# A change to a kernel

A Trainium2 kernel in raw Bass. Each change is traced through the code before it is run; then its result is given, and at the end why.

## The inputs

From the reference program:

~~~python
D_MODEL = 1024
BATCH = 1
SEQ = 512
DEPTH = 2
N_MIXERS = 3
EXPAND = 2
D_INNER = EXPAND * D_MODEL
GLA_HEADS = 4
GLA_DK = D_MODEL // GLA_HEADS
GLA_DV = D_INNER // GLA_HEADS
GLA_RANK = 16
GLA_GATE_NORM = 16.0
GLA_CHUNK = 64
DSA_HEADS = 16
DSA_HEAD_DIM = D_INNER // DSA_HEADS
IDX_HEADS = 8
IDX_DIM = 64
TOPK_MAX = 256
Q_BLOCK = 128
ATTN_SCALE = DSA_HEAD_DIM ** -0.5
INDEX_SCALE = (IDX_HEADS ** -0.5) * (IDX_DIM ** -0.5)
CONV_WIDTH = 31
ROPE_THETA = 500000.0
DSA_ROT_DIM = DSA_HEAD_DIM // 4
IDX_ROT_DIM = IDX_DIM // 4
PLE_DIM = 256
ALPHA = (2 * DEPTH) ** 0.25
BETA = (8 * DEPTH) ** -0.25
NORM_EPS = 1e-5
GLA_IN = 2 * GLA_HEADS * GLA_DK + 2 * D_INNER + GLA_RANK
DSA_IN = 2 * D_INNER + 2 * DSA_HEAD_DIM + IDX_HEADS * IDX_DIM + IDX_DIM + IDX_HEADS
CONV_IN = 3 * D_INNER
DEPTH_2 = 1
N_GROUPS = 5
HEAD_DIM = 64
GROUP_HEADS = 4
GROUP_W = GROUP_HEADS * HEAD_DIM
MIX_W = N_GROUPS * GROUP_W
N_MEM = 256
CHUNK = 128
CONV_K = 4
RWKV_DECAY_RANK = 16
EPS = 1e-6
def setup_inputs(seed=0):
    out = dict(first_inputs(seed))
    for name, value in second_inputs(seed + 1).items():
        if name != "x":
            out[name + "_2"] = value
    return out
def setup_inputs(seed=0):
    import zlib
    import numpy as np
    out = dict(_drawn_inputs(seed))
    spreads = {}
    factors = {'gla_b_a': 5.111,
     'gla_gn_g': 8.0,
     'sgu_norm_g_2': 24.543,
     'sgu_b_2': 11.357,
     'fox_q_g_2': 8.0,
     'fox_k_g_2': 8.0,
     'mlstm_conv_b_2': 24.234,
     'mlstm_i_b_2': 64.0,
     'mlstm_f_b_2': 39.76,
     'rwkv_w2_2': 7.352,
     'rwkv_a0_2': 6.832,
     'rwkv_k_k_2': 200.0,
     'rwkv_k_a_2': 3.127,
     'rwkv_ln_g_2': 9.198,
     'mem_norm_g_2': 8.0,
     'mem_q_g_2': 8.0,
     'mem_k_g_2': 8.0,
     'mlstm_out_g_2': 6.084}
    for name, (base, spread) in spreads.items():
        noise = np.random.default_rng([zlib.crc32(name.encode()), seed]).standard_normal(out[name].shape)
        drawn = base * np.exp(spread * noise) if base else spread * noise
        out[name] = jnp.asarray(drawn.astype(out[name].dtype))
    for name, factor in factors.items():
        out[name] = (out[name] * factor).astype(out[name].dtype)
    return out
~~~

## The kernel

This version passes the check below. Parts that the changes do not touch are left out, as marked.

~~~python
from contextlib import ExitStack
import numpy as np
import concourse.bass as bass
from concourse import mybir
from concourse.alu_op_type import AluOpType as ALU
F32 = mybir.dt.float32
F32R = mybir.dt.float32r
I32 = mybir.dt.int32
U32 = mybir.dt.uint32
ACT = mybir.ActivationFunctionType
AX = mybir.AxisListType.X
P = 128
T = 512
NT = T // P
D = 1024
KD = D // P
# ... lines 17 to 21 left out
RING = 2
# ... lines 23 to 26 left out
GLA_HEADS, GLA_DK, GLA_DV, GLA_RANK, GLA_CHUNK, GATE_NORM = 4, 256, 512, 16, 64, 16.0
NCH = T // GLA_CHUNK
# ... lines 29 to 32 left out
        self.past = {}
# ... lines 34 to 49 left out
    def add(self, name, n):
        self.count[name] += n
        return n
# ... lines 53 to 59 left out
class Program:
# ... lines 61 to 63 left out
        self.sem = Semaphores(nc, self.ctx)
# ... lines 65 to 78 left out
        self.chunks = []
# ... lines 80 to 83 left out
    def add_chunk(self, w, ranges, row=0, split=True, most=D):
        rows = min(most, w.shape[0] - row)
        sources, at = [], 0
# ... lines 87 to 90 left out
    def add_sources(self, sources, k, cols, split=True):
# ... lines 92 to 97 left out
    def add_rows(self, w, tiles, a, b):
        sources, at = [], 0
# ... lines 100 to 113 left out
    def release(self, name):
        self.chunk_used.append((self.sem[name], self.sem.count[name]))
# ... lines 116 to 151 left out
    def chunk(self, pe, n):
        _, k, cols, split, landed = self.chunks[n]
        if split is None:
            pe.wait_ge(self.w_landed[n % RING], landed)
            return self.slot(self.w_ring, n % RING, k, cols)
        pe.wait_ge(self.w_low_made, split + 1)
        return [self.slot(w, split % RING, k, cols) for w in (self.w_high, self.w_low)]
    def product(self, out, lhs, rhs, first=True, last=True, check=True):
        return self.nc.tensor.matmul(out, lhs, rhs, start=first, stop=last, skip_group_check=not check)
# ... lines 161 to 167 left out
    sem, past, add = g.sem, g.sem.past, g.sem.add
# ... lines 169 to 177 left out
def to_feature_major_act(g, act, seen, dst, nk, n, banks, scale=None):
    sem, past, add = g.sem, g.sem.past, g.sem.add
# ... lines 180 to 183 left out
def to_feature_major_dve(g, dve, seen, dst, nk, n, banks, scale=None):
    sem, past, add = g.sem, g.sem.past, g.sem.add
# ... lines 186 to 193 left out
def columns(parts, k, cols=slice(None)):
    return [part[:, k, cols] for part in parts]
def split_feature_major_pe(g, pe, before, src, nk, nt, banks, ks=None):
    sem, past, add = g.sem, g.sem.past, g.sem.add
# ... lines 198 to 204 left out
def split_feature_major_act(g, act, before, dst, nk, banks, scale=None, ks=None):
    sem, past, add = g.sem, g.sem.past, g.sem.add
# ... lines 207 to 210 left out
def split_feature_major_dve(g, dve, before, dst, nk, banks, scale=None, ks=None):
    sem, past, add = g.sem, g.sem.past, g.sem.add
# ... lines 213 to 217 left out
def phase_load(g):
    nc, t, ps = g.nc, g.t, g.ps
    NFQ = HALF + IDX_HALF
    sem, past, count, add = g.sem, g.sem.past, g.sem.count, g.sem.add
# ... lines 222 to 225 left out
    with ExitStack() as stack:
# ... lines 227 to 234 left out
        both = g.sb(stack, "both", [P, 2, NT, NFQ])
# ... lines 236 to 239 left out
        if block:
# ... lines 241 to 264 left out
            def _(dve):
                nc.vector.memset(vec_rows[:], 0.0).then_inc(sem[vecs_cleared], add(vecs_cleared, 1))
                step = "rope_step"
# ... lines 268 to 302 left out
                    nc.vector.tensor_tensor(out[:], m[:], g.same64[:], ALU.mult).then_inc(sem["masks64"], add("masks64", 1))
# ... lines 304 to 318 left out
                dve.wait_ge(sem["masks64"], past["masks64"] + 2)
# ... lines 320 to 344 left out
            def _(pool):
# ... lines 346 to 354 left out
                for part, high, done in ((slice(0, KD // 2), (sem["first_high"], past["first_high"] + 1), sem["first_low"]), (slice(KD // 2, KD), (g.w_high_made, 1), g.w_low_made)):
                    pool.wait_ge(*high)
                    nc.gpsimd.tensor_tensor(g.slot(g.w_low, 0, k, cols)[:, part], g.slot(g.w_ring, 0, k, cols)[:, part],
                                            g.slot(g.w_high, 0, k, cols)[:, part].bitcast(F32), ALU.subtract).then_inc(done, 1)
# ... lines 359 to 361 left out
                for i, mask in enumerate(g.levelT + [g.level1]):
                    m = 2 ** i if i < len(g.levelT) else 1
                    n = P // (2 * m)
                    view = mask[:].rearrange("p (b x) -> p b x", x=2 * m)
                    up = 0 if i < len(g.levelT) else 1
                    for a, (base, cm, pattern) in enumerate(((-up * m, 1, [[-2 * m, n], [0, 2 * m]]), (up * m + m - 1, -1, [[2 * m, n], [0, 2 * m]]),
                                                            ((up - 1) * m, 0, [[0, n], [1 - 2 * up, 2 * m]]))):
# ... lines 369 to 374 stand in the diff
    g.tables_copied = sem["tables_copied"], count["tables_copied"]
    g.cols_made = made_cols
    g.sem.end_phase(barrier=False)
def phase_gla(g, mix_a, mix_b, gT, first):
    nc, t = g.nc, g.t
    sem, past, count, add = g.sem, g.sem.past, g.sem.count, g.sem.add
    NF = GLA_HEADS * GLA_DK // P
    DT = GLA_DK // P
    C = GLA_CHUNK
    AHEAD = NT - 1
    with ExitStack() as stack:
# ... lines 386 to 402 left out
        sq = qT[:, 0, :]
# ... lines 404 to 409 left out
        ps = g.ps
# ... lines 411 to 428 left out
        if block:
            @block.tensor
            def _(pe):
# ... lines 432 to 499 left out
                def outputs(h):
# ... lines 501 to 640 left out
            def _(dve):
# ... lines 642 to 689 left out
                for f in range(NF):
                    n = NF + f
                    step = to_end[:, f % 2, :]
# ... lines 693 to 735 left out
    g.sem.end_phase(barrier=False)
def turn_token_tile_pe(g, pe, seen, src, j, banks):
    sem, past, add = g.sem, g.sem.past, g.sem.add
    for half, bank in enumerate(banks):
# ... lines 740 to 744 left out
    sem, past, add = g.sem, g.sem.past, g.sem.add
    for half, bank in enumerate(banks):
# ... lines 747 to 750 left out
    sem, past, add = g.sem, g.sem.past, g.sem.add
    for half, bank in enumerate(banks):
        dve.wait_ge(sem["turned_high"], past["turned_high"] + seen + half + 1)
        at = slice(half * KD // 2, (half + 1) * KD // 2), slice(j * P, (j + 1) * P)
# ... lines 755 to 758 left out
    sem, past, count, add = g.sem, g.sem.past, g.sem.count, g.sem.add
# ... lines 760 to 763 left out
    ps = g.ps
# ... lines 765 to 1073 left out
    g.sem.end_phase(barrier=False)
DSA_HEADS, DH, IDX_HEADS, IDX_DIM, TOPK = 16, 128, 8, 64, 128
# ... lines 1076 to 1087 left out
    nc, t, ps = g.nc, g.t, g.ps
    sem, past, count, add = g.sem, g.sem.past, g.sem.count, g.sem.add
# ... lines 1090 to 1472 left out
    g.sem.end_phase(barrier=False)
GH, HD = 4, 64
GW = GH * HD
N_MEM = 256
MT = N_MEM // P
# ... lines 1478 to 1487 left out
MIX_TILES = 5 * GW // P
# ... lines 1489 to 1501 left out
    nc, t, ps = g.nc, g.t, g.ps
    sem, past, count, add = g.sem, g.sem.past, g.sem.count, g.sem.add
# ... lines 1504 to 1506 left out
    tiles = []
    def tok(c, col, width, engine, what):
        tiles.extend((w2[c], col, width, j, engine, what) for j in range(NT))
    def fm(c, col, n, engine, what, width=P):
# ... lines 1511 to 1532 left out
        per = D // T
# ... lines 1534 to 1544 left out
        sq = [s.mixT[:, 4 * MT + half, :].rearrange("p (a d) -> p a d", d=GW) for half in range(2)]
        ss = s.head_ss
# ... lines 1547 to 1854 left out
    g.sem.end_phase(barrier=False)
def to_gated(g, pe, y, banks, name="y"):
    sem, add = g.sem, g.sem.add
# ... lines 1858 to 1862 left out
    sem, past, add = g.sem, g.sem.past, g.sem.add
# ... lines 1864 to 1871 left out
def phase_fox(g, s, mem_chunk):
    nc, t, ps = g.nc, g.t, g.ps
    sem, past, count, add = g.sem, g.sem.past, g.sem.count, g.sem.add
    K = HD + 1
    PAIRS = GH // 2
# ... lines 1877 to 2152 left out
    g.sem.end_phase(barrier=False)
def phase_branches(g, s):
    nc, t, ps = g.nc, g.t, g.ps
    sem, past, count, add = g.sem, g.sem.past, g.sem.count, g.sem.add
    PAIRS = GH // 2
    W = HD + 1
    with ExitStack() as stack:
# ... lines 2160 to 2169 left out
        y, sq = (g.room[:, 2, 2 * i:2 * i + 2, :].rearrange("p a (b d) -> p (a b) d", d=GW) for i in range(2))
        ss = g.sb(stack, "mlstm_ss", [P, NT * GH])
# ... lines 2172 to 2185 left out
        if block:
            @block.tensor
            def _(pe):
# ... lines 2189 to 2207 left out
                def scores(p, tiles):
# ... lines 2209 to 2215 left out
                    for i in tiles:
                        for b in range(2):
                            rows = slice(b * HD, (b + 1) * HD)
                            bank, cols = score_place(b, i)
# ... lines 2220 to 2233 left out
                def mem_logits(r):
# ... lines 2235 to 2238 left out
                    for n in (0, 2, 1, 3):
                        h, j = round_of(r, n)
                        rows = slice((h % 2) * HD, (h % 2 + 1) * HD)
# ... lines 2242 to 2322 left out
                    act.wait_ge(sem["before"], past["before"] + 1)
# ... lines 2324 to 2352 left out
            def _(pool):
                r_, k_, step = s.shifted[:, 0:PAIRS, :], s.shifted[:, PAIRS:2 * PAIRS, :], "key_step"
# ... lines 2355 to 2379 left out
            def _(dve):
# ... lines 2381 to 2395 left out
                def weighted(p, tiles):
                    for i in tiles:
                        dve.wait_ge(sem["mlstm_scores"], past["mlstm_scores"] + NT * p + (i + 1 if i < NT - 2 else NT))
                        for b in range(2):
                            h = 2 * p + b
                            bank, cols = score_place(b, i)
# ... lines 2402 to 2432 left out
                    nc.vector.tensor_tensor(s.decay[:], s.log_decay[:], s.decay[:], ALU.subtract).then_inc(sem["before"], add("before", 1))
# ... lines 2434 to 2472 left out
                nc.vector.tensor_tensor(v, v, ss[:].unsqueeze(2).to_broadcast([P, NT * GH, HD]), ALU.mult).then_inc(sem["mlstm_scaled"], add("mlstm_scaled", 1))
# ... lines 2474 to 2479 left out
def phase_rwkv(g, s, w_out):
    nc, t, ps = g.nc, g.t, g.ps
    sem, past, count, add = g.sem, g.sem.past, g.sem.count, g.sem.add
    C = 64
    PAIRS = GH // 2
    LEVELS = 6
# ... lines 2486 to 2493 stand in the diff
        end_decay = s.end_decay
        tok = new("rwkv_tok", [P, 4, NT, GW])
        bonus = new("bonus", [P, NT, GH])
        WT = new("WT", [P, PAIRS, T])
# ... lines 2498 to 2514 stand in the diff
        early = (slice(0, 3), slice(3, 6), slice(8, 10))
        early_tiles = [k for k in range(MIX_TILES) if k not in OWN]
        early_units = [(c, j) for c in range(D // CHUNK) for j in range(NT)]
        early_bank = lambda u: 6 + u % 2
        first_early = range(NCH)
# ... lines 2520 to 2524 left out
        with nc.Block("rwkv_prep", no_gpsimd_drain=True) as block:
# ... lines 2526 to 2529 left out
                    nc.vector.tensor_tensor(ar[:, i, :, 0, :], tiles(s.kk[:])[:, i], tiles(s.decay[:])[:, i], ALU.mult).then_inc(sem["at"], add("at", 1))
                for i in range(PAIRS):
                    nc.vector.tensor_tensor(ar[:, i, :, 1, :], tiles(r_)[:, i], tiles(s.decay_at[:])[:, i], ALU.mult).then_inc(sem["rt"], add("rt", 1))
                dve.wait_ge(sem["at"], past["at"] + PAIRS)
                nc.vector.tensor_tensor(s.kk[:], s.kk[:], s.a_gate[:], ALU.mult).then_inc(sem["b_made"], add("b_made", 1))
                dve.wait_ge(sem["b_made"], past["b_made"] + 1)
                nc.vector.tensor_tensor(bt[:], s.kk[:], s.grow[:], ALU.mult).then_inc(sem["bt"], add("bt", 1))
                nc.vector.tensor_tensor(kt[:], k_, s.grow[:], ALU.mult).then_inc(sem["kt"], add("kt", 1))
                dve.wait_ge(sem["bt"], past["bt"] + 1)
# ... lines 2539 to 2541 left out
                        nc.vector.tensor_tensor(ch(h)[:, i], ch(x[:])[:, i], end_decay[:, i, :].unsqueeze(2).to_broadcast([P, NCH, C]), ALU.mult).then_inc(sem["hats"], add("hats", 1))
# ... lines 2543 to 2552 left out
            def _(pe):
# ... lines 2554 to 2557 left out
                for n, which in enumerate(which for which in order for _ in range(NT // 2)):
# ... lines 2559 to 2561 left out
                    if which < 2:
                        pe.wait_ge(sem["hats"], past["hats"] + PAIRS * (which + 1))
                    elif which == 3:
                        pe.wait_ge(sem["at"], past["at"] + PAIRS)
                    for j in (2 * j2, 2 * j2 + 1):
                        for i in range(PAIRS):
                            src = (hats[0][:, i, j * P:(j + 1) * P], hats[1][:, i, j * P:(j + 1) * P], v_[:, i, j * P:(j + 1) * P], ar[:, i, j, 0, :])[which]
                            at = (j - 2 * j2) * GW + i * P
                            ins = nc.tensor.transpose(ps[:, 4 + n % 4, at:at + P], src, g.ident[:])
                    ins.then_inc(sem["tok_turned"], add("tok_turned", 1))
            @block.sync
# ... lines 2573 to 2682 stand in the diff
                    if c:
                        pe.wait_ge(sem["state_new"], past["state_new"] + PAIRS * c)
                    for h in range(GH):
                        rows = slice((h % 2) * HD, (h % 2 + 1) * HD)
                        ins = g.product(ps[toks, h % 2, (h // 2) * HD:(h // 2 + 1) * HD], WT[rows, h // 2, c * C:(c + 1) * C], state[rows, c, h // 2, :])
                    ins.then_inc(sem["WS_ready"], add("WS_ready", 1))
# ... lines 2689 to 2707 stand in the diff
                to_gated(g, pe, y, [4, 5])
                w = g.chunk(pe, w_out + D // CHUNK)
                pe.wait_ge(sem["state_new"], past["state_new"] + PAIRS * NCH)
                pe.wait_ge(sem["early_added"], past["early_added"] + len(early_units))
                pe.wait_ge(sem["y_gated"], past["y_gated"] + len(OWN))
                pe.wait_ge(sem["own_low"], past["own_low"] + len(OWN))
                for u, (n, j) in enumerate(own_units):
                    for i, k in enumerate(OWN):
# ... lines 2716 to 2720 left out
            def _(act):
                g.split_high(act, w_out + 1)
                for tiles in early:
                    nc.scalar.activation(s.mix_parts[0][:, tiles, :], s.mixT[:, tiles, :], ACT.Copy).then_inc(sem["mix_high"], add("mix_high", 1))
                for m in range(1, LEVELS):
                    for j in range(NT):
                        n = NT * (m - 1) + j
# ... lines 2728 to 2737 stand in the diff
                for j in range(NT):
                    act.wait_ge(sem["U_ready"], past["U_ready"] + j - j % 2 + 2)
# ... lines 2740 to 2747 stand in the diff
                y_squares(2)
                y_squares(3)
                act.wait_ge(sem["y_mean_sq"], past["y_mean_sq"] + 1)
                nc.scalar.activation(ss[:], ss[:], ACT.Sqrt).then_inc(sem["y_root"], add("y_root", 1))
                g.split_high(act, len(g.chunks))
                for i, k in enumerate(OWN):
                    act.wait_ge(sem["y_gated"], past["y_gated"] + i + 1)
                    nc.scalar.activation(s.mix_parts[0][:, k, :], s.mixT[:, k, :], ACT.Copy).then_inc(sem["own_high"], add("own_high", 1))
            @block.gpsimd
            def _(pool):
                g.split_low(pool, w_out + 1)
                pool.wait_ge(sem["mix_high"], past["mix_high"] + len(early))
                for i, k in enumerate(early_tiles):
                    pool.wait_ge(sem["Cm_made"], past["Cm_made"] + 5 + i)
                    nc.gpsimd.tensor_tensor(s.mix_parts[1][:, k, :], s.mixT[:, k, :], s.mix_parts[0][:, k, :].bitcast(F32), ALU.subtract).then_inc(sem["mix_low"], add("mix_low", 1))
                pool.wait_ge(sem["U_ready"], past["U_ready"] + NT)
                g.split_low(pool)
# ... lines 2765 to 2794 stand in the diff
                for n in range(total):
# ... lines 2796 to 2814 stand in the diff
                    nc.vector.tensor_tensor(heads(bonus_v[:, j, :]), heads(tok[:, 2, j, :]), bonus[:, j, :].unsqueeze(2).to_broadcast([P, GH, HD]), ALU.mult).then_inc(sem["bonus_v"], add("bonus_v", 1))
                dve.wait_ge(sem["x_back"], past["x_back"] + 16)
                def early_added(u):
                    c, j = early_units[u]
                    cols = slice(c * CHUNK, (c + 1) * CHUNK)
                    dve.wait_ge(sem["early_ready"], past["early_ready"] + u + 1)
                    nc.vector.tensor_tensor(x_back[:, j, cols], x_back[:, j, cols], ps[:, early_bank(u), 0:CHUNK], ALU.add).then_inc(sem["early_added"], add("early_added", 1))
                by_pair = lambda x, odd: x.rearrange("p (i b d) -> p b i d", b=2, d=HD)[:, odd]
                for c in range(NCH):
                    j, b = c // 2, c % 2
                    toks = slice(b * C, (b + 1) * C)
                    dve.wait_ge(sem["WS_ready"], past["WS_ready"] + c + 1)
                    dve.wait_ge(sem["U_copied"], past["U_copied"] + NT)
                    for odd in range(2):
                        ins = nc.vector.scalar_tensor_tensor(out=by_pair(sa[toks, j, :], odd), scalar=-1.0, in1=by_pair(U[toks, j, :], odd),
                                                             in0=ps[toks, odd, 0:PAIRS * HD].rearrange("p (i d) -> p i d", d=HD),
                                                             op0=ALU.mult, op1=ALU.subtract)
# ... lines 2832 to 2835 left out
                    for i in range(PAIRS):
                        nc.vector.scalar_tensor_tensor(out=state[:, c + 1, i, :], in0=state[:, c, i, :], scalar=end_decay[:, i, c:c + 1],
                                                                           in1=ps[:, 2 + i, 0:C], op0=ALU.mult, op1=ALU.add).then_inc(sem["state_new"], add("state_new", 1))
# ... lines 2839 to 2845 stand in the diff
                    elif j == 1:
                        early_added(NCH + 1)
                dve.wait_ge(sem["y_sums"], past["y_sums"] + NT)
                nc.vector.tensor_scalar(ss[:], ss[:], 1.0 / HD, RMS_EPS, ALU.mult, ALU.add).then_inc(sem["y_mean_sq"], add("y_mean_sq", 1))
                early_added(10)
                dve.wait_ge(sem["y_root"], past["y_root"] + 1)
# ... lines 2852 to 2858 stand in the diff
                    nc.vector.tensor_tensor(y[:, j, :], y[:, j, :], s.gains[:, 6, :], ALU.mult).then_inc(sem["y_gain"], add("y_gain", 1))
                early_added(12)
                dve.wait_ge(sem["bonus_v"], past["bonus_v"] + NT)
                for j in range(NT):
                    dve.wait_ge(sem["y_gain"], past["y_gain"] + j + 1)
                    nc.vector.tensor_tensor(y[:, j, :], y[:, j, :], bonus_v[:, j, :], ALU.add).then_inc(sem["y_final"], add("y_final", 1))
# ... lines 2865 to 2872 left out
                dve.wait_ge(sem["early_added"], past["early_added"] + len(early_units))
# ... lines 2874 to 2890 left out
def second_block(g, first):
# ... lines 2892 to 2894 left out
    with ExitStack() as kept:
        new = lambda name, shape: g.sb(kept, name, shape)
# ... lines 2897 to 2902 left out
        with ExitStack() as raw:
# ... lines 2904 to 2907 left out
            with ExitStack() as mid:
                new = lambda name, shape: g.sb(mid, name, shape)
# ... lines 2910 to 2932 left out
                s.late = g.sb(kept, "late", [P, 8, T], side="right")
# ... lines 2934 to 2942 left out
def build(nc, t, out, upto=99, dump=None):
    g = Program(nc, t, out)
    with g.ctx:
# ... lines 2946 to 2948 left out
        g.room = g.alias("branch_room", [P, 3, KD, COLS], F32, g.ring_at)
        names = ("ident", "ones", "not_before", "after", "same64", "not_before64", "after64")
        g.ident, g.ones, g.not_before, g.after, g.same64, g.not_before64, g.after64 = (sb(name, [P, P]) for name in names)
        g.keep_state = sb("keep_state", [P, T])
# ... lines 2953 to 2958 stand in the diff
        g.idx_cos, g.idx_sin = (g.sb(rope_stack, n, [P, T]) for n in ("idx_cos", "idx_sin"))
        g.head_cos, g.head_sin = (g.sb(rope_stack, n, [2 * HALF, T]) for n in ("head_cos", "head_sin"))
        g.x_dram = nc.dram_tensor("x_scratch", [P, NT, D], F32, kind="Internal").ap()
        g.ps = g.ctx.enter_context(nc.psum_tensor("ps", [P, 8, COLS], F32))
        g.vec_rows, at = [], {}
        row = 0
        def vec(name, view, width=P):
            nonlocal row
            rows = view.shape[0]
# ... lines 2968 to 3060 left out
~~~

## The check

Each version is built for the chip and then run in the instruction-level simulator with its race detector on. The run must end, and the outputs must be finite and agree with the reference within bounds. A version can fail by a data race, a semaphore race, a deadlock, NaN or inf, wrong values, a read of memory that it has not written, or a refusal by the build. The simulator fills memory that was never written with NaN and refuses most reads of bytes that still belong to an earlier tile.

## Change 1, to the kernel above

~~~diff
--- before.py
+++ after.py
@@ -369,6 +369,17 @@
                         src = g.ones[:].rearrange("p (b x) -> p b x", x=2 * m) if a == 0 else view
                         nc.gpsimd.affine_select(out=view, in_=src, compare_op=ALU.is_ge, fill=0.0, base=base, pattern=pattern, channel_multiplier=cm).then_inc(sem[const_made], add(const_made, 1))
                         pool.wait_ge(sem[const_made], count[const_made])
+                HALF_P = P // 2
+                fold = lambda out, m: nc.gpsimd.tensor_tensor(out, m[:, 0:HALF_P], m[:, HALF_P:P], ALU.add).then_inc(sem["folded"], add("folded", 1))
+                for mask in g.levelT[:1] + g.levelT[2:] + [g.level1]:
+                    fold(mask[:, 0:HALF_P], mask)
+                pool.wait_ge(sem["folded"], past["folded"] + len(g.levelT))
+                fold(g.levelT[0][:, HALF_P:P], g.levelT[1])
+                fold(g.level1[:, HALF_P:P], g.ident)
+                pool.wait_ge(sem["folded"], past["folded"] + len(g.levelT) + 2)
+                pool.wait_ge(sem["masks64"], past["masks64"] + 2)
+                fold(g.pair_mask[:, 0:HALF_P], g.after64)
+                fold(g.pair_mask[:, HALF_P:P], g.not_before64)
     g.turn_tables = turn_tables
     g.x_turned = sem["turned_low"], past["turned_low"]
     g.first_low = sem["first_low"], count["first_low"]
@@ -2486,8 +2497,8 @@
     with ExitStack() as stack:
         new = lambda name, shape: g.sb(stack, name, shape)
         shifted = s.shifted
-        LT = new("LT", [P, NT, GH, P])
-        RBT = new("RBT", [P, NT, GH, P])
+        LR = new("LR", [P, NT, GH, 2, C])
+        T2 = new("T2", [P, NT, 2, GH, C])
         ar = new("ar", [P, PAIRS, NT, 2, P])
         bt = new("bt", [P, PAIRS, T])
         kt = new("kt", [P, PAIRS, T])
@@ -2498,17 +2509,20 @@
         U = new("U", [P, NT, GW])
         sa = new("sa", [P, NT, GW])
         state = new("rwkv_state", [P, NCH + 1, PAIRS, C])
-        MTt = new("MTt", [P, NT, GH, P])
-        RKT = new("RKT", [P, NT, GH, P])
-        rooms = [g.room[:, i, h * NT:(h + 1) * NT].rearrange("p j (h t) -> p j h t", t=P) for i in range(2) for h in range(2)]
-        first_slot = g.chunks[w_out][3] % RING
-        Ti, TiT = rooms[1 - first_slot], rooms[3 - first_slot]
-        Cm = bt[:].rearrange("p a (h t) -> p a h t", h=GH)
-        bonus_v = MTt[:].rearrange("p j h t -> p (j h t)")[:, 0:NT * GW].rearrange("p (j d) -> p j d", j=NT)
+        MR = new("MR", [P, NT, GH, 2, C])
+        bonus_v = new("bonus_v", [P, NT, GW])
+        LT, RBT, MTt, RKT = LR[:, :, :, 0], LR[:, :, :, 1], MR[:, :, :, 0], MR[:, :, :, 1]
+        Ti, TiT = T2[:, :, 0], T2[:, :, 1]
+        place_of = lambda h: h % 2 * PAIRS + h // 2
+        block_rows = [slice(b * C, (b + 1) * C) for b in range(2)]
+        unit, level1, levelT = g.level1[:, C:P], g.level1[:, 0:C], [m[:, 0:C] for m in g.levelT[:1]] + [g.levelT[0][:, C:P]] + [m[:, 0:C] for m in g.levelT[2:]]
+        over = lambda m, n: m.unsqueeze(1).to_broadcast([P, n, C])
+        Cm = bt[:, 0].rearrange("p (n h t) -> p n h t", n=2, h=GH)
         ss = new("rwkv_ss", [P, NT * GH])
-        flat = lambda x, i: x[:].rearrange("p j h t -> p (j h t)")[:, i * PAIRS * T:(i + 1) * PAIRS * T].rearrange("p (a t) -> p a t", a=PAIRS)
-        hats = flat(MTt, 0), flat(MTt, 1)
-        X = s.late[:, 0:4, :].rearrange("p a (h t) -> p a h t", h=GH)
+        flat = MR[:].rearrange("p j h w t -> p (j h w t)")
+        hats = [flat[:, i * PAIRS * T:(i + 1) * PAIRS * T].rearrange("p (a t) -> p a t", a=PAIRS) for i in range(2)]
+        X = s.late[:, 0:NT // 2, :].rearrange("p a (j h t) -> p (a j) h t", j=2, h=GH)
+        y_scratch = lambda j: LR[:, j, 0:2].rearrange("p h w t -> p (h w t)")
         y = U
         x_back = s.late[:].rearrange("p (j a) t -> p j (a t)", j=NT)
         OWN = OWN_TILES
@@ -2573,110 +2587,117 @@
             def _(sp):
                 g.load_chunks(sp)
         g.sem.end_phase()
-        y_in = lambda j: ps[:, 4 + j // 2, (j % 2) * GW:(j % 2 + 1) * GW]
+        y_in = lambda j: ps[:, 4:6, j * P:(j + 1) * P]
         g.load_limit = len(g.chunks)
         doubled = NT * (LEVELS - 1)
         with nc.Block("rwkv", no_gpsimd_drain=True) as block:
             @block.tensor
             def _(pe):
                 for j in range(NT):
-                    tile = slice(j * P, (j + 1) * P)
                     for a, x in enumerate((bt, kt)):
+                        n = 2 * j + a
+                        if n >= 2:
+                            pe.wait_ge(sem["pair_masked"], past["pair_masked"] + n - 1)
                         for i in range(PAIRS):
-                            n = 2 * PAIRS * j + PAIRS * a + i
-                            if n >= 2:
-                                pe.wait_ge(sem["pair_masked"], past["pair_masked"] + 2 * (n - 2) + 2)
-                            for b in range(2):
-                                rows = slice(b * HD, (b + 1) * HD)
-                                ins = g.product(ps[:, 2 * (n % 2) + b, 0:2 * P], x[rows, i, tile], ar[rows, i, j].rearrange("p a t -> p (a t)"))
-                            ins.then_inc(sem["pair_ready"], add("pair_ready", 1))
+                            for k, out in enumerate(block_rows):
+                                toks = slice(j * P + k * C, j * P + (k + 1) * C)
+                                for b, rows in enumerate(block_rows):
+                                    ins = g.product(ps[out, 2 * (n % 2) + b, i * 2 * C:(i + 1) * 2 * C].rearrange("p (w t) -> p w t", w=2), x[rows, i, toks], ar[rows, i, j, :, out])
+                        ins.then_inc(sem["pair_ready"], add("pair_ready", 1))
                     if j >= 2:
-                        pe.wait_ge(sem["Ti_init"], past["Ti_init"] + j - 1)
-                    for h in range(GH):
-                        rows = slice((h % 2) * HD, (h % 2 + 1) * HD)
-                        ins = g.product(ps[:, 4 + 2 * (j % 2) + h % 2, (h // 2) * P:(h // 2 + 1) * P], ar[rows, h // 2, j, 0, :], bt[rows, h // 2, tile])
+                        pe.wait_ge(sem["T_init"], past["T_init"] + j - 1)
+                    for i in range(PAIRS):
+                        for k, out in enumerate(block_rows):
+                            toks = slice(j * P + k * C, j * P + (k + 1) * C)
+                            for b, rows in enumerate(block_rows):
+                                ins = g.product(ps[out, 4 + 2 * (j % 2) + b, i * C:(i + 1) * C], ar[rows, i, j, 0, out], bt[rows, i, toks])
                     ins.then_inc(sem["L_ready"], add("L_ready", 1))
                 units = [(m, j) for m in range(1, LEVELS) for j in range(NT)]
                 def first_product(n):
                     m, j = units[n]
                     pe.wait_ge(sem["Cm_made"], past["Cm_made"] + n + 1)
                     if m > 1:
-                        pe.wait_ge(sem["TiT_new"], past["TiT_new"] + n - NT + 1)
+                        pe.wait_ge(sem["T_new"], past["T_new"] + n - NT + 1)
                     else:
-                        pe.wait_ge(sem["TiT_init"], past["TiT_init"] + j + 1)
-                        pe.wait_ge(sem["Ti_init"], past["Ti_init"] + NT)
-                        pe.wait_ge(sem["pair_masked"], past["pair_masked"] + 2 * 2 * PAIRS * NT)
+                        pe.wait_ge(sem["T_init"], past["T_init"] + NT)
                     if n >= 2:
                         pe.wait_ge(sem["X_copied"], past["X_copied"] + n - 1)
                     for h in range(GH):
-                        ins = g.product(ps[:, n % 2, h * P:(h + 1) * P], Cm[:, n % 2, h, :], Ti[:, j, h, :])
+                        for rows in block_rows:
+                            ins = g.product(ps[rows, n % 2, h * C:(h + 1) * C], Cm[rows, n % 2, h, :], Ti[rows, j, h, :])
                     ins.then_inc(sem["X_ready"], add("X_ready", 1))
                 first_product(0)
                 for n, (m, j) in enumerate(units):
                     if n + 1 < len(units):
                         first_product(n + 1)
                     pe.wait_ge(sem["X_copied"], past["X_copied"] + n + 1)
-                    if n >= 2:
-                        pe.wait_ge(sem["TiT_new"], past["TiT_new"] + n - 1)
-                    if m < LEVELS - 1:
-                        if n >= 2:
-                            pe.wait_ge(sem["Ti_new"], past["Ti_new"] + n - 1)
+                    if n >= 4:
+                        pe.wait_ge(sem["T_new"], past["T_new"] + n - 3)
+                    for w in range(2):
+                        if w == 0 and m == LEVELS - 1:
+                            continue
                         for h in range(GH):
-                            ins = g.product(ps[:, 2 + n % 2, h * P:(h + 1) * P], TiT[:, j, h, :], X[:, j, h, :])
-                        ins.then_inc(sem["Y_ready"], add("Y_ready", 1))
-                    for h in range(GH):
-                        ins = g.product(ps[:, 4 + n % 2, h * P:(h + 1) * P], X[:, j, h, :], TiT[:, j, h, :])
+                            for rows in block_rows:
+                                sides = TiT[rows, j, h, :], X[rows, j, h, :]
+                                ins = g.product(ps[rows, 2 + n % 4, (w * GH + h) * C:(w * GH + h + 1) * C], sides[w], sides[1 - w])
                     ins.then_inc(sem["YT_ready"], add("YT_ready", 1))
+                pe.wait_ge(sem["T_new"], past["T_new"] + NT * (LEVELS - 1))
                 for j in range(NT):
-                    pe.wait_ge(sem["TiT_new"], past["TiT_new"] + NT * (LEVELS - 2) + j + 1)
-                    if j == 0:
-                        pe.wait_ge(sem["X_copied"], past["X_copied"] + NT * (LEVELS - 1))
-                        pe.wait_ge(sem["TiT_new"], past["TiT_new"] + NT * (LEVELS - 1))
-                    for h in range(GH):
-                        rows = slice((h % 2) * HD, (h % 2 + 1) * HD)
-                        at = (h // 2) * T + j * P
-                        ins = g.product(ps[rows, h // 2, j * P:(j + 1) * P], tok[:, 3, j, h * HD:(h + 1) * HD], TiT[:, j, h, :])
+                    for i in range(PAIRS):
+                        for b, out in enumerate(block_rows):
+                            for k, rows in enumerate(block_rows):
+                                h = 2 * i + b
+                                ins = g.product(ps[out, k, (i * NT + j) * C:(i * NT + j + 1) * C], tok[rows, 3, j, h * HD:(h + 1) * HD], TiT[rows, j, place_of(h), :])
                     ins.then_inc(sem["WT_ready"], add("WT_ready", 1))
                     for h in range(GH):
-                        ins = g.product(ps[:, 2 + j // 2, (j % 2) * GW + h * HD:(j % 2) * GW + (h + 1) * HD], MTt[:, j, h, :], tok[:, 2, j, h * HD:(h + 1) * HD])
+                        for rows in block_rows:
+                            ins = g.product(ps[rows, 2 + j // 2, (j % 2) * GW + h * HD:(j % 2) * GW + (h + 1) * HD], MTt[rows, j, place_of(h), :], tok[rows, 2, j, h * HD:(h + 1) * HD])
                     ins.then_inc(sem["Mv_ready"], add("Mv_ready", 1))
                 for j in range(NT):
                     pe.wait_ge(sem["Mv_copied"], past["Mv_copied"] + j + 1)
                     for h in range(GH):
-                        ins = g.product(ps[:, 4 + j // 2, (j % 2) * GW + h * HD:(j % 2) * GW + (h + 1) * HD], TiT[:, j, h, :], sa[:, j, h * HD:(h + 1) * HD])
+                        for rows in block_rows:
+                            ins = g.product(ps[rows, 4 + j // 2, (j % 2) * GW + h * HD:(j % 2) * GW + (h + 1) * HD], TiT[rows, j, place_of(h), :], sa[rows, j, h * HD:(h + 1) * HD])
                     ins.then_inc(sem["U_ready"], add("U_ready", 1))
                 pe.wait_ge(sem["WT_copied"], past["WT_copied"] + PAIRS)
                 pe.wait_ge(sem["U_copied"], past["U_copied"] + NT)
                 outputs = [(j, h) for j in range(NT) for h in (0, 2, 1, 3)]
-                def output(j, h):
+                def within(j, h):
+                    bank, at = 4 + h % 2, slice(j * P + h // 2 * HD, j * P + (h // 2 + 1) * HD)
                     cols = slice(h * HD, (h + 1) * HD)
-                    rows = slice((h % 2) * HD, (h % 2 + 1) * HD)
-                    bank = 4 + j // 2
-                    at = slice((j % 2) * GW + h * HD, (j % 2) * GW + (h + 1) * HD)
-                    g.product(ps[:, bank, at], RKT[:, j, h, :], tok[:, 2, j, cols], True, False, check=False)
-                    g.product(ps[:, bank, at], RBT[:, j, h, :], sa[:, j, cols], False, False, check=False)
-                    for half in range(2):
-                        out = slice(half * C, (half + 1) * C)
+                    for rows in block_rows:
+                        g.product(ps[rows, bank, at], RKT[rows, j, place_of(h), :], tok[rows, 2, j, cols], True, False, check=False)
+                    for rows in block_rows:
+                        g.product(ps[rows, bank, at], RBT[rows, j, place_of(h), :], sa[rows, j, cols], False, False, check=False)
+                def across(j, h):
+                    bank, at = 4 + h % 2, slice(j * P + h // 2 * HD, j * P + (h // 2 + 1) * HD)
+                    rows = block_rows[h % 2]
+                    for half, out in enumerate(block_rows):
                         ins = g.product(ps[out, bank, at], ar[rows, h // 2, j, 1, out], state[rows, 2 * j + half, h // 2, :], False, half == 1, check=False)
                     if h == 3:
                         ins.then_inc(sem["y_ready"], add("y_ready", 1))
                 chunk = [None]
-                def early_out(u):
+                def early_out(u, parts=(0, 1)):
                     c, j = early_units[u]
-                    if j == 0:
-                        chunk[0] = g.chunk(pe, w_out + c)
-                    if u == 0:
-                        pe.wait_ge(sem["mix_low"], past["mix_low"] + len(early_tiles))
-                    if u < 2:
-                        pe.wait_ge(sem["U_copied"], past["U_copied"] + NT)
-                    else:
-                        pe.wait_ge(sem["early_added"], past["early_added"] + u - 1)
+                    if 0 in parts:
+                        if j == 0:
+                            chunk[0] = g.chunk(pe, w_out + c)
+                        if u == 0:
+                            pe.wait_ge(sem["mix_low"], past["mix_low"] + len(early_tiles))
+                        if u < 2:
+                            pe.wait_ge(sem["U_copied"], past["U_copied"] + NT)
+                        else:
+                            pe.wait_ge(sem["early_added"], past["early_added"] + u - 1)
+                    half = len(early_tiles) // 2
                     for i, k in enumerate(early_tiles):
+                        if i // half not in parts:
+                            continue
                         ins = g.split_product(ps[:, early_bank(u), 0:CHUNK], columns(s.mix_parts, k, slice(j * P, (j + 1) * P)), columns(chunk[0], i),
                                               i == 0, i == len(early_tiles) - 1)
-                    ins.then_inc(sem["early_ready"], add("early_ready", 1))
-                    if j == NT - 1:
-                        g.release("early_ready")
+                    if 1 in parts:
+                        ins.then_inc(sem["early_ready"], add("early_ready", 1))
+                        if j == NT - 1:
+                            g.release("early_ready")
                 for c in range(NCH):
                     j, b = c // 2, c % 2
                     toks = slice(b * C, (b + 1) * C)
@@ -2689,19 +2710,23 @@
                     place = [(slice(h * HD, (h + 1) * HD), ps[(h % 2) * HD:(h % 2 + 1) * HD, 2 + h // 2, 0:C]) for h in range(GH)]
                     for cols, out in place:
                         g.product(out, tok[toks, 1, j, cols], tok[toks, 2, j, cols], True, False, check=False)
-                    early_out(first_early[c])
+                    pending = outputs[2 * (c - 2):2 * (c - 1)] if c >= 2 else []
+                    for o in pending:
+                        within(*o)
+                    early_out(first_early[c], (0,))
                     pe.wait_ge(sem["sa_ready"], past["sa_ready"] + c + 1)
                     for cols, out in place:
                         ins = g.product(out, tok[toks, 0, j, cols], sa[toks, j, cols], False, True, check=False)
                     ins.then_inc(sem["S_ready"], add("S_ready", 1))
-                    for n in range(2 * (c - 1), 2 * c):
-                        if n >= 0:
-                            output(*outputs[n])
+                    for o in pending:
+                        across(*o)
+                    early_out(first_early[c], (1,))
+                for o in outputs[2 * (NCH - 2):]:
+                    within(*o)
                 early_out(NCH)
+                for o in outputs[2 * (NCH - 2):]:
+                    across(*o)
                 early_out(NCH + 1)
-                pe.wait_ge(sem["early_added"], past["early_added"] + NCH + 1)
-                for n in range(2 * (NCH - 1), len(outputs)):
-                    output(*outputs[n])
                 for u in range(NCH + 2, len(early_units)):
                     early_out(u)
                 pe.wait_ge(sem["y_final"], past["y_final"] + NT)
@@ -2728,10 +2753,10 @@
                         act.wait_ge(sem["X_ready"], past["X_ready"] + n + 1)
                         if m > 1:
                             act.wait_ge(sem["YT_ready"], past["YT_ready"] + n - NT + 1)
-                        nc.scalar.activation(X[:, j], ps[:, n % 2, :].rearrange("p (h t) -> p h t", h=GH), ACT.Copy).then_inc(sem["X_copied"], add("X_copied", 1))
+                        nc.scalar.activation(X[:, j], ps[:, n % 2, 0:GH * C].rearrange("p (h t) -> p h t", h=GH), ACT.Copy).then_inc(sem["X_copied"], add("X_copied", 1))
                 act.wait_ge(sem["WT_ready"], past["WT_ready"] + NT)
                 for i in range(PAIRS):
-                    nc.scalar.activation(WT[:, i, :], ps[:, i, :], ACT.Copy).then_inc(sem["WT_copied"], add("WT_copied", 1))
+                    nc.scalar.activation(WT[:, i, :].rearrange("p (j k t) -> p k j t", j=NT, k=2), ps[:, 0:2, i * NT * C:(i + 1) * NT * C].rearrange("p k (j t) -> p k j t", j=NT), ACT.Copy).then_inc(sem["WT_copied"], add("WT_copied", 1))
                 for j in range(NT):
                     act.wait_ge(sem["Mv_ready"], past["Mv_ready"] + j - j % 2 + 2)
                     nc.scalar.activation(sa[:, j, :], ps[:, 2 + j // 2, (j % 2) * GW:(j % 2 + 1) * GW], ACT.Copy).then_inc(sem["Mv_copied"], add("Mv_copied", 1))
@@ -2740,8 +2765,8 @@
                     nc.scalar.activation(U[:, j, :], ps[:, 4 + j // 2, (j % 2) * GW:(j % 2 + 1) * GW], ACT.Copy).then_inc(sem["U_copied"], add("U_copied", 1))
                 g.split_high(act, w_out + 3)
                 def y_squares(j):
-                    act.wait_ge(sem["y_ready"], past["y_ready"] + j - j % 2 + 2)
-                    nc.scalar.activation(RBT[:, j, 0:2, :].rearrange("p h t -> p (h t)"), y_in(j), ACT.Square).then_inc(sem["y_sq"], add("y_sq", 1))
+                    act.wait_ge(sem["y_ready"], past["y_ready"] + NT)
+                    nc.scalar.activation(y_scratch(j).rearrange("p (b x) -> p b x", b=2), y_in(j), ACT.Square).then_inc(sem["y_sq"], add("y_sq", 1))
                 y_squares(0)
                 y_squares(1)
                 g.split_high(act, w_out + 4)
@@ -2765,30 +2790,25 @@
             @block.vector
             def _(dve):
                 for j in range(NT):
-                    for a, dsts in enumerate(((LT, RBT), (MTt, RKT))):
-                        for i in range(PAIRS):
-                            n = 2 * PAIRS * j + PAIRS * a + i
-                            dve.wait_ge(sem["pair_ready"], past["pair_ready"] + n + 1)
-                            both = ps[:, 2 * (n % 2):2 * (n % 2) + 2, 0:2 * P].rearrange("p b (w t) -> p b w t", w=2)
-                            for w, (dst, mask) in enumerate(zip(dsts, (g.after64, g.not_before64))):
-                                nc.vector.tensor_tensor(dst[:, j, 2 * i:2 * i + 2, :], both[:, :, w, :],
-                                                                              mask[:].unsqueeze(1).to_broadcast([P, 2, P]), ALU.mult).then_inc(sem["pair_masked"], add("pair_masked", 1))
+                    for a, dst in enumerate((LR, MR)):
+                        n = 2 * j + a
+                        dve.wait_ge(sem["pair_ready"], past["pair_ready"] + n + 1)
+                        nc.vector.tensor_tensor(dst[:, j].rearrange("p (b i) w t -> p b i (w t)", b=2), ps[:, 2 * (n % 2):2 * (n % 2) + 2, 0:PAIRS * 2 * C].rearrange("p b (i x) -> p b i x", i=PAIRS),
+                                                g.pair_mask[:].unsqueeze(1).unsqueeze(1).to_broadcast([P, 2, PAIRS, 2 * C]), ALU.mult).then_inc(sem["pair_masked"], add("pair_masked", 1))
                     dve.wait_ge(sem["L_ready"], past["L_ready"] + j + 1)
-                    wide = lambda x: x[:].unsqueeze(1).to_broadcast([P, GH, P])
-                    step = "Ti_step"
-                    for b in range(2):
-                        nc.vector.tensor_tensor(Ti[:, j, b:GH:2, :], ps[:, 4 + 2 * (j % 2) + b, 0:PAIRS * P].rearrange("p (h t) -> p h t", h=PAIRS),
-                                                        g.level1[:].unsqueeze(1).to_broadcast([P, PAIRS, P]), ALU.mult).then_inc(sem[step], add(step, 1))
-                    dve.wait_ge(sem["pair_masked"], past["pair_masked"] + 2 * (2 * PAIRS * (j + 1)))
-                    nc.vector.tensor_tensor(TiT[:, j], LT[:, j], wide(g.levelT[0]), ALU.mult).then_inc(sem[step], add(step, 1))
-                    dve.wait_ge(sem[step], past[step] + 3 * j + 3)
-                    nc.vector.tensor_tensor(Ti[:, j], wide(g.ident), Ti[:, j], ALU.subtract).then_inc(sem["Ti_init"], add("Ti_init", 1))
-                    nc.vector.tensor_tensor(TiT[:, j], wide(g.ident), TiT[:, j], ALU.subtract).then_inc(sem["TiT_init"], add("TiT_init", 1))
+                    step = "T_step"
+                    nc.vector.tensor_tensor(Ti[:, j].rearrange("p (b i) t -> p b i t", b=2), ps[:, 4 + 2 * (j % 2):6 + 2 * (j % 2), 0:PAIRS * C].rearrange("p b (i t) -> p b i t", i=PAIRS),
+                                            level1.unsqueeze(1).unsqueeze(1).to_broadcast([P, 2, PAIRS, C]), ALU.mult).then_inc(sem[step], add(step, 1))
+                    dve.wait_ge(sem["pair_masked"], past["pair_masked"] + 2 * j + 2)
+                    nc.vector.tensor_tensor(TiT[:, j], LT[:, j], over(levelT[0], GH), ALU.mult).then_inc(sem[step], add(step, 1))
+                    dve.wait_ge(sem[step], past[step] + 2 * j + 2)
+                    both = T2[:, j].rearrange("p w h t -> p (w h) t")
+                    nc.vector.tensor_tensor(both, over(unit, 2 * GH), both, ALU.subtract).then_inc(sem["T_init"], add("T_init", 1))
                 def mask(n):
                     m, j = n // NT + 1, n % NT
                     if n >= 2:
                         dve.wait_ge(sem["X_ready"], past["X_ready"] + n - 1)
-                    nc.vector.tensor_tensor(Cm[:, n % 2], LT[:, j], g.levelT[m][:].unsqueeze(1).to_broadcast([P, GH, P]), ALU.mult).then_inc(sem["Cm_made"], add("Cm_made", 1))
+                    nc.vector.tensor_tensor(Cm[:, n % 2], LT[:, j], over(levelT[m], GH), ALU.mult).then_inc(sem["Cm_made"], add("Cm_made", 1))
                 total = NT * (LEVELS - 1)
                 mask(0)
                 mask(1)
@@ -2796,19 +2816,14 @@
                     m, j = n // NT + 1, n % NT
                     if n + 2 < total:
                         mask(n + 2)
-                    if m < LEVELS - 1:
-                        dve.wait_ge(sem["Y_ready"], past["Y_ready"] + n + 1)
-                        if n >= NT:
-                            dve.wait_ge(sem["Ti_new"], past["Ti_new"] + n - NT + 1)
-                        else:
-                            dve.wait_ge(sem["Ti_init"], past["Ti_init"] + NT)
-                        nc.vector.tensor_tensor(Ti[:, j], Ti[:, j], ps[:, 2 + n % 2, :].rearrange("p (h t) -> p h t", h=GH), ALU.subtract).then_inc(sem["Ti_new"], add("Ti_new", 1))
                     dve.wait_ge(sem["YT_ready"], past["YT_ready"] + n + 1)
                     if n >= NT:
-                        dve.wait_ge(sem["TiT_new"], past["TiT_new"] + n - NT + 1)
+                        dve.wait_ge(sem["T_new"], past["T_new"] + n - NT + 1)
                     else:
-                        dve.wait_ge(sem["TiT_init"], past["TiT_init"] + NT)
-                    nc.vector.tensor_tensor(TiT[:, j], TiT[:, j], ps[:, 4 + n % 2, :].rearrange("p (h t) -> p h t", h=GH), ALU.subtract).then_inc(sem["TiT_new"], add("TiT_new", 1))
+                        dve.wait_ge(sem["T_init"], past["T_init"] + NT)
+                    w = slice(0, 2) if m < LEVELS - 1 else slice(1, 2)
+                    both = T2[:, j, w].rearrange("p w h t -> p (w h) t")
+                    nc.vector.tensor_tensor(both, both, ps[:, 2 + n % 4, w.start * GH * C:2 * GH * C].rearrange("p (h t) -> p h t", t=C), ALU.subtract).then_inc(sem["T_new"], add("T_new", 1))
                 heads = lambda x: x.rearrange("p (h d) -> p h d", d=HD)
                 dve.wait_ge(sem["Mv_ready"], past["Mv_ready"] + NT)
                 for j in range(NT):
@@ -2839,7 +2854,7 @@
                     early_added(first_early[c])
                 for j in range(NT):
                     dve.wait_ge(sem["y_sq"], past["y_sq"] + j + 1)
-                    sq = RBT[:, j, 0:2, :].rearrange("p h t -> p (h t)")
+                    sq = y_scratch(j)
                     nc.vector.tensor_reduce(ss[:, j * GH:(j + 1) * GH], sq.rearrange("p (h d) -> p h d", d=HD), AX, ALU.add).then_inc(sem["y_sums"], add("y_sums", 1))
                     if j == 0:
                         early_added(NCH)
@@ -2852,7 +2867,8 @@
                 nc.vector.reciprocal(ss[:], ss[:]).then_inc(sem["y_rstd"], add("y_rstd", 1))
                 dve.wait_ge(sem["y_rstd"], past["y_rstd"] + 1)
                 for j in range(NT):
-                    nc.vector.tensor_tensor(heads(y[:, j, :]), heads(y_in(j)), ss[:, j * GH:(j + 1) * GH].unsqueeze(2).to_broadcast([P, GH, HD]), ALU.mult).then_inc(sem["y_steps"], add("y_steps", 1))
+                    nc.vector.tensor_tensor(y[:, j, :].rearrange("p (i b d) -> p b i d", b=2, d=HD), y_in(j).rearrange("p b (i d) -> p b i d", d=HD),
+                                            ss[:, j * GH:(j + 1) * GH].rearrange("p (b i) -> p b i", b=2).unsqueeze(3).to_broadcast([P, 2, PAIRS, HD]), ALU.mult).then_inc(sem["y_steps"], add("y_steps", 1))
                 early_added(11)
                 for j in range(NT):
                     dve.wait_ge(sem["y_steps"], past["y_steps"] + j + 1)
@@ -2953,6 +2969,7 @@
         g.cols = sb("cols", [P, P])
         g.level1 = sb("level1", [P, P])
         g.levelT = [sb(f"levelT{i}", [P, P]) for i in range(6)]
+        g.pair_mask = g.levelT[1]
         g.x_stack = g.ctx.enter_context(ExitStack())
         g.xT = [g.sb(g.x_stack, f"xT_{part}", [P, KD, T], F32R, side="right") for part in ("high", "low")]
         rope_stack = g.ctx.enter_context(ExitStack())
~~~

### Trace

1. Hunks in order.
 - Load, Pool: folds `levelT`, `level1`, `ident`, `after64`, `not_before64` to 64-wide masks; semaphore `folded`.
 - Rwkv allocation: `LR`, `T2`, `MR`, `bonus_v` replace `LT`, `RBT`, `MTt`, `RKT` and the room slots; `Cm`, `hats`, `X`, `y_scratch` are new views.
 - PE: 64x64 block products, banks 0-3 for pairs, 4-7 for L, 0/1 for X, 2-5 for Y/YT, then WT, Mv and U. `output` is split into `within` and `across`, and `early_out` gets parts.
 - ACT: X, WT and y square views.
 - DVE: merged masking, `T_init`, `T_new`, y layout.
 - Build: `g.pair_mask = g.levelT[1]`.

2. Folds. `g.levelT[:1] + g.levelT[2:] + [g.level1]` is 1+4+1 = 6 folds, and the wait is `len(g.levelT)` = 6. `levelT[0][:, HALF_P:P]` is overwritten after that wait, so its old right half has been read. `pair_mask` overwrites `levelT[1]` after the wait for 8, by which time `levelT[1]` has been read. Could `after64` be unmade? `pool.wait_ge(sem["masks64"], past["masks64"] + 2)` covers its two DVE writes. Each mask is block diagonal with blocks of at most 64, so adding halves loses nothing. All operands are in SBUF and legal for GpSimd. The rwkv block follows `g.sem.end_phase()` after the preparation block.

3. Space. Before: four buffers of 4*4*128*4 = 8 KiB. Now: `LR`, `T2`, `MR` at 8 KiB and `bonus_v` at 4 KiB, 28 KiB against 32. It shrinks. `hats` fills 2*1024 elements of `MR`'s 2048.

4. Pair products. n = 2j+a; banks are 2*(n%2)+b, columns i*128. n=2 waits `pair_masked` 1, n=7 waits 6: the mask of n-2 has read the banks. Could two row tiles meet in one bank? Rows b go to bank b, so row tiles use separate banks. The destination order `(b i)` equals `place_of(h)` = (h%2)*2 + h//2. `pair_mask` gives `after` at w=0 and `not_before` at w=1, matching the `LT` and `RBT` views.

5. L and T_init. j=2 waits `T_init` 1, so tile 0's L has been read. `T_step` rises by 2 a tile and the wait is 2j+2. `unit` is the folded identity. `levelT[1]` of the local list is `g.levelT[0][:, C:P]`, not the overwritten buffer. `Cm` lies on `bt[:, 0]`, 2*4*64 = 512 elements; DVE reached it after `L_ready` 4, the last read of `bt`.

6. Doubling loop, 20 units. The removed `pair_masked` wait: is bank 0 free at n=0? `T_init` 4 comes after DVE's wait for `pair_masked` 8, which closes it. Second product: bank 2+n%4, eight 64-column parts = 512. n=4 waits `T_new` 1, n=19 waits 16: unit n-4 is finished. X reuse: ACT waits `YT_ready` n-3, enough for the same j. DVE's combined update waits `YT_ready` n+1, after the PE's reads of both `Ti` and `TiT`. For m=5, `w = slice(1, 2)` reads columns 256:512 only, those written. `mask(n+2)` waits `X_ready` n+1, which the PE gives before it needs `Cm_made` n+3. There is no cycle here.

7. Diagonal blocks of X, Mv and U put rows 0-63 and 64-127 in one bank from two row tiles. Is that a collision? Outputs lie in different quadrants, and the Trainium skill's PSUM page gives its measured collision for row tiles in one bank and quadrant. The broader vendor wording warns about a bank, so this carries some doubt. Nothing printed shows a refusal.

8. WT, Mv, U. The PE waits for all 20 `T_new`; its last `X_copied` wait was 20, which frees banks 0-1. WT lands at `ps[out, k, (i*4+j)*64]`, at most 512, and ACT's `p k j t` view restores token order. Mv uses `place_of(h)`. `bonus_v` no longer lies on `MTt`.

9. Does the x_back load on `s.late` wait on a removed name such as `TiT_new`? That sync code is left out; `doubled` is kept and `YT_ready` still counts 20. No finding rests on it.

10. Recurrence, c=2: `pending` = outputs[0:2] = (0,0), (0,2). `sa` of chunks 0 and 1 was waited for at `sa_ready` 2, and state 1 at `state_new`. Tail: outputs[12:16] need state 7, waited for at c=7. The reads are ordered.

11. Is the accumulation kept across the split? In `within`, `bank, at = 4 + h % 2, ...`. For (0,0): bank 4, columns 0:64. `RKT` has first=True on each 64-row half, then `RBT` adds; the bits of columns 0:64 are set. For (0,2): bank 4 again, columns 64:128, and `RKT` has first=True on both halves. The Trainium skill's PSUM page says such a matmul clears the written bits over the whole 2 KiB bank in the quadrants written. So columns 0:64 keep their data with bits clear, while columns 64:128 end set.

12. Then `across(0, 0)`: `g.product(ps[out, bank, at], ar[...], state[...], False, half == 1, check=False)`. Its bits are clear, so it overwrites. The RKT and RBT sums for head 0 are lost. In chunk 0 the incoming state is the starting one, and the result is the state term alone. `across(0, 2)` adds properly. `check=False` passes `skip_group_check=True`, so no group check stops it.

13. Does another place restore the bits? Between the two calls come `early_out` in banks 6/7 and the S products in banks 2/3; none writes bank 4. The removed `output` ran each head's four products before the next head's first=True. At c=3 the pair is (0,1), (0,3), both in bank 5: head 1 is lost. c=7: (2,1), (2,3), head 1 of tile 2. Tail: (3,0), (3,2), (3,1), (3,3) all go within before across, so heads 0 and 1 are lost. Heads 0 and 1 go wrong in every tile.

14. Remaining. `y_ready` rises once a tile to 4, and ACT waits for 4 before squaring. `y_scratch` overwrites `LR` only then, after its last PE read. Order `(b i)` in `ss` agrees with the `p b i d` multiply, and `y` returns to natural head order. `early_out(9)` waits `early_added` 8, which DVE reaches in its c=7 trip; `early_out(10)` waits 9, which `early_added(8)` gives after `y_sums` of tile 0. That needs the across products issued earlier. No deadlock appears.

15. Weighing: the cleared bits are certain on every schedule, raise no error and leave finite numbers. Normalisation does not restore a missing term for two of four heads. The diagonal row tiles and the unseen sync wait are weaker doubts. The forecast is finite but wrong values.

Verdict before the run: it gives wrong values (chance of passing: 12 in 100).

### Result

The version failed with a data race.

~~~text
PsumBankConflict: PSUM bank conflict (core 0): PE WRITE(ps) and the earlier PE WRITE(ps) both use PSUM bank 4, partitions 64-95, and nothing orders them: the earlier instruction is PE instruction #8641 and engine PE is only synchronized with PE instructions through #8629. PSUM collision: two Tensor Engine matmuls from different row tiles (stationary operands at SBUF partitions 64 and 0, tiling mode 64x64) write the same PSUM bank quadrant (partitions 64-127 and 64-127) without ordering. The PE array runs different row tiles of one tiling mode concurrently; on trn2 this is NRT error 1004 (PSUM_COLLISION) at 4 or more fp32 columns per matmul and silently wrong sums at 1-2 columns.
Prior Instruction I-14086 :  PE Matmult out=[dt.float32@ps_set+264256:[[4096, 64], [1, 64]]] in=[dt.float32@sa_set+65664:[[1024, 64], [1, 64]], dt.float32@LR_set+131264:[[2048, 64], [1, 64]]] start_tensor_calc=False stop_tensor_calc=False tile_size=(64, 64) tile_position=(64, 64) 
Current Instruction I-14106 :  PE Matmult out=[dt.float32@ps_set+264192:[[4096, 64], [1, 64]]] in=[dt.float32@rwkv_state_set+128:[[1152, 64], [1, 64]], dt.float32@ar_set+192:[[2048, 64], [1, 64]]] start_tensor_calc=False stop_tensor_calc=True tile_size=(64, 64) tile_position=(0, 64) 
~~~

## Trying a fix

The prior write, stationary `LR_set`, is `within(0, 2)`: its `RBT` product from row tile 64 into bank 4, partitions 64-127, columns 64-127. The current write, moving `rwkv_state_set`, is `across(0, 0)`: row tile 0, same partitions, columns 0-63. The `sa_ready` wait between them follows only `WS_ready`, issued before `within`. Cutting `RKT` and `RBT` to 64 rows set this off. A repair here is a completion wait or an explicit drain between the halves. The tail has the reverse slip: `across(2, 1)` and `across(2, 3)` write bank 5 from row tile 64, then `within(3, 1)` writes it from row tile 0 with no wait. Steps 11 to 13 hold too: the second head's `True` clears the first's bits, so only `h < 2` may start.

~~~diff
--- before.py
+++ after.py
@@ -2667,10 +2667,12 @@
                     cols = slice(h * HD, (h + 1) * HD)
                     for rows in block_rows:
-                        g.product(ps[rows, bank, at], RKT[rows, j, place_of(h), :], tok[rows, 2, j, cols], True, False, check=False)
+                        g.product(ps[rows, bank, at], RKT[rows, j, place_of(h), :], tok[rows, 2, j, cols], h < 2, False, check=False)
                     for rows in block_rows:
-                        g.product(ps[rows, bank, at], RBT[rows, j, place_of(h), :], sa[rows, j, cols], False, False, check=False)
+                        ins = g.product(ps[rows, bank, at], RBT[rows, j, place_of(h), :], sa[rows, j, cols], False, False, check=False)
+                    ins.then_inc(sem["y_within"], add("y_within", 1))
                 def across(j, h):
                     bank, at = 4 + h % 2, slice(j * P + h // 2 * HD, j * P + (h // 2 + 1) * HD)
                     rows = block_rows[h % 2]
+                    pe.wait_ge(sem["y_within"], count["y_within"])
                     for half, out in enumerate(block_rows):
                         ins = g.product(ps[out, bank, at], ar[rows, h // 2, j, 1, out], state[rows, 2 * j + half, h // 2, :], False, half == 1, check=False)
@@ -2722,4 +2724,5 @@
                         across(*o)
                     early_out(first_early[c], (1,))
+                pe.wait_ge(sem["y_ready"], past["y_ready"] + NT - 1)
                 for o in outputs[2 * (NCH - 2):]:
                     within(*o)
~~~

Each `across` now waits for every `within` issued so far, and the tail waits for `y_ready` 3, which `across(2, 3)` raises at c=7. Both counts come from earlier PE instructions, so no cycle arises. Bank reuse inside the loop is ordered by `sa_ready` and `state_new`. With `h < 2`, the second head finds clear bits, overwrites once and then accumulates. One semaphore is added, fewer than the change removed. The left-out `x_back` load or other hidden waits may still hold a fault. Chance of passing: 76 in 100.

The patched version passed the check.

The run confirms that the patched version ends without a race and with values in bounds, though not on a chip. No hunk was tested alone, so the tail wait and `h < 2` rest on the code. The patch cures the ordering, with some excess: in the tail each `across` waits for all four `within` calls, both banks included.

## Why change 1 failed

The rule that decides is in the message and on the Trainium skill's PSUM page: different row tiles of one tiling mode must not write one bank and quadrant unordered, and PE program order does not supply that order.

Before the change the `RKT` and `RBT` products took all 128 rows, so they were not 64-row tiles of the same mode as the state products. The state products of a pair shared a parity of `h`, hence a row tile, and the tail stood behind a wait on `early_added`, which the change removed.

The second fault has its own rule: a first=True product clears the bits of its whole bank in the quadrants written, so it must not fall inside another head's open sum there. `output` finished each head first.

The page measures error 1004 for such writes from 4 columns up, and these have 64. Whether this pair, with other matmuls between, would overlap was not run.

The trace in hindsight. Step 7 asked the right question but tested only products whose input and output rows agree. Step 12 quoted the `across` product and looked only at written bits. Step 10's "The reads are ordered" left the writes unchecked, and step 13 dismissed the work between the calls without asking whether any wait covers `within`. No wait between `within` and `across` counts a PE increment made at or after `within`: `sa_ready` follows a `WS_ready` issued earlier, and the `early_added` wait in `early_out` follows earlier units. That showed it.

The fault of steps 11 to 13 follows from the zero-region rule, but step 15 ranked it first; the run reported the race, and no value comparison of the failing version is shown. The patched version removes both, so its pass does not show which wrong values the second alone would have given.

To carry over. When matmuls use only part of the array's rows, list for each write the stationary operand's partitions, output quadrant and bank; where two row tiles of one tiling mode meet in one bank and quadrant, find a completion wait or an explicit drain between them, since PE order does not suffice.
